# A change to a kernel

A Trainium2 kernel in raw Bass. Each change is traced through the code before it is run; then its result is given, and at the end why.

## The inputs

From the reference program:

~~~python
D_MODEL = 1024
BATCH = 1
SEQ = 512
DEPTH = 1
CHUNK = 64
POOL_WIDTH = D_MODEL // 2
POOL_GROUPS = 4
POOL_GROUP_DIM = POOL_WIDTH // POOL_GROUPS
POOL_WINDOWS = (2, 4, 8, 16)
CONV_WIDTH = D_MODEL // 2
CONV_K = 31
D_FF = 4 * D_MODEL
IN_COLS = POOL_WIDTH + 2 * CONV_WIDTH + 2 * D_MODEL
EPS = 1e-6
DEPTH_2 = 2
N_A_LAYERS = DEPTH_2 // 2
N_B_LAYERS = DEPTH_2 - N_A_LAYERS
A_HEADS = 8
A_DK = 128
A_DV = 128
A_CONV = 4
A_CHUNK = 64
A_QK = A_HEADS * A_DK
A_V = A_HEADS * A_DV
A_IN = 2 * A_QK + 2 * A_V + 2 * A_HEADS
B_HEADS = 16
B_KV_HEADS = 4
B_GROUP = B_HEADS // B_KV_HEADS
B_DH = 64
B_WINDOW = 128
B_BLOCK = 128
FFN_DIM = 2816
FFN_CONV = 3
_drawn_inputs = setup_inputs
def setup_inputs(seed=0):
    out = dict(first_inputs(seed))
    for name, value in second_inputs(seed + 1).items():
        if name != "x":
            out[name + "_2"] = value
    return out
def setup_inputs(seed=0):
    import zlib
    import numpy as np
    out = dict(_drawn_inputs(seed))
    spreads = {}
    factors = {'conv_ln_b': 5.376,
     'a_onorm_2': 3.128,
     'kv_norm_2': 4.917,
     'kv_b_2': 5.575,
     'b_norm_2': 8.0,
     'b_b_q_2': 8.0,
     'b_b_o_2': 14.699,
     'f_conv_b_2': 4.492,
     'b_sinks_2': 8.0}
    for name, (base, spread) in spreads.items():
        noise = np.random.default_rng([zlib.crc32(name.encode()), seed]).standard_normal(out[name].shape)
        drawn = base * np.exp(spread * noise) if base else spread * noise
        out[name] = __import__('jax').numpy.asarray(drawn.astype(out[name].dtype))
    for name, factor in factors.items():
        out[name] = (out[name] * factor).astype(out[name].dtype)
    return out
~~~

## The kernel

This version passes the check below. Parts that the changes do not touch are left out, as marked.

~~~python
from contextlib import ExitStack
import numpy as np
import concourse.bass as bass
from concourse import mybir
from concourse.alu_op_type import AluOpType as ALU
ACT = mybir.ActivationFunctionType
F32 = mybir.dt.float32
F32R = mybir.dt.float32r
# ... lines 9 to 14 stand in the diff
CONV_K = 31
FPAD = 2
APAD = 3
HEADS = 8
SLOTS = 4
# ... lines 20 to 26 left out
U_BRANCH = U_GATE + 16
U_WO = U_BRANCH + 8
U_MLP = U_WO + 8
# ... lines 30 to 32 left out
MID_GROUPS = (8, 8, 6)
U_KV = U_FFN0 + sum(2 * g + 8 for g in MID_GROUPS)
U_Q = U_KV + 4
U_BO = U_Q + 8
U_FFN1 = U_BO + 8
# ... lines 38 to 60 left out
def build(nc, io):
    with ExitStack() as ctx:
        def sb(name, cols, dt=F32):
            return ctx.enter_context(nc.sbuf_tensor(name, [P, cols], dt))
# ... lines 65 to 84 stand in the diff
            if tag in NORMS and kind in KINDS:
                return "norm_" + kind, NORMS[tag][KINDS[kind]]
            if tag in ("f0", "f1") and kind in FFN_STEPS:
                return "ffn_" + kind, FFN_STEPS[kind] if tag == "f1" else 0
            return name, 0
        def S(name):
            name = shared(name)[0]
            if name not in sems:
                sems[name] = ctx.enter_context(nc.semaphore(name))
            return sems[name]
        X = sb("X", KT * T)
        pairA = (sb("A_hi", KT * T, F32R), sb("A_lo", KT * T, F32R))
        pairB = (sb("B_hi", KT * T, F32R), sb("B_lo", KT * T, F32R))
        Y = sb("Y", KT * T)
        raw = sb("w_raw", SLOTS * 1024)
        w_hi = sb("w_hi", SLOTS * 1024, F32R)
        w_lo = sb("w_lo", SLOTS * 1024, F32R)
        par = sb("par", NPAR)
        half = sb("half", 8 + 96 + 22 * 3 + 22)
        cst = sb("cst", NCONST)
        ones = sb("ones", P)
        mhalf = sb("mhalf", 2 * NCH)
        R = sb("R", T)
        SQ = sb("SQ", 2 * T)
        SS = sb("SS", T)
        tok = sb("tok", 64)
# ... lines 111 to 113 left out
        rowp, tailw = small[:, 0:48], small[:, 48:48 + KT * 16]
        pw = (sb("pw_hi", 512, F32R), sb("pw_lo", 512, F32R))
        ps = [ctx.enter_context(nc.psum_tensor(f"ps{b}", [P, 512], F32)) for b in range(8)]
        def par_col(name, k=0):
            c = _cols[name][0] + k
            return par[:, c:c + 1] if isinstance(c, int) else par[:, bass.ds(c, 1)]
        def tile(buf, m, n=1):
            return buf[:, m * T:(m + n) * T] if isinstance(m, int) else buf[:, bass.ds(m * T, n * T)]
        ident = cst[:, C_ID:C_ID + P]
        tri = cst[:, C_TRI:C_TRI + P]
        TW = (pw[0][:, 0:KT * 16], pw[1][:, 0:KT * 16])
# ... lines 125 to 154 left out
        def count(name, n):
            return n + CREDIT.get(name, 0) + shared(name)[1]
# ... lines 157 to 159 left out
        def rnd(base, i):
            assert base % SLOTS == 0
            return base // SLOTS + i
# ... lines 163 to 186 left out
        def unit_wait(pe, r, s):
            pe.wait_ge(S(f"w_hi{s}"), count(f"w_hi{s}", r + 1))
            pe.wait_ge(S(f"w_lo{s}"), count(f"w_lo{s}", r + 1))
            pe.wait_ge(S(f"evac{(s + 2) % SLOTS}"), count(f"evac{(s + 2) % SLOTS}", r + 1 if s >= 2 else r))
        def blocks(pe, bank, s, pair, first, n, at=0, wait=None):
            for k in range(n):
# ... lines 193 to 195 left out
                hi, lo = tile(pair[0], first + k), tile(pair[1], first + k)
# ... lines 197 to 200 left out
        def part_blocks(pe, bank, s, pair, first, end, total=KT, wait=None):
            for k in range(first, end):
                if wait:
                    wait(k)
                c = slice(s * 1024 + k * P, s * 1024 + (k + 1) * P)
                hi, lo = tile(pair[0], k), tile(pair[1], k)
                pe.matmul(ps[bank][:], w_hi[:, c], hi, start=k == 0, stop=False)
                pe.matmul(ps[bank][:], w_hi[:, c], lo, start=False, stop=False)
                last = pe.matmul(ps[bank][:], w_lo[:, c], hi, start=False, stop=k == total - 1)
            return last
        def two_units(pe, r, pair, wait, late, n=KT):
# ... lines 212 to 275 left out
        def open_late(pe, r, pair, tag, spare, late=2):
# ... lines 277 to 289 left out
        def unit(pe, r, s, pair, n=KT, wait=None):
            unit_wait(pe, r, s)
            blocks(pe, s % 2, s, pair, 0, n, wait=wait).then_inc(S(f"unit_done{s}"), 1)
        def evac_wait(eng, r, s):
            eng.wait_ge(S(f"unit_done{s}"), count(f"unit_done{s}", r + 1))
# ... lines 295 to 329 left out
        def first_sum_squares(dve):
            for m in range(1, KT):
                dve.wait_ge(S("n0_sq"), count("n0_sq", m + 1))
                if m > 1:
# ... lines 334 to 349 stand in the diff
                                           in1=tile(pair[0], m).bitcast(F32), op0=ALU.mult, op1=ALU.subtract)\
                .then_inc(S(tag + "_lo"), 1)
        def sum_squares(pool, tag, n):
            for m in range(1, n - (tag in POST)):
                pool.wait_ge(S(tag + "_sq"), count(tag + "_sq", m + 1))
                if m > 1:
# ... lines 356 to 371 stand in the diff
            for c in range(NCH):
                last = pe.matmul(ps[bank][:, c:c + 1], SS[:, c * P:(c + 1) * P], ones[:, 0:1],
                                 start=c == 0, stop=c == NCH - 1)
            last.then_inc(S(tag + "_sum"), 1)
        def token_mean(dve, tag, bank, n):
# ... lines 377 to 404 stand in the diff
        def pair_wait(tag):
            def wait(pe):
                def at(k):
                    pe.wait_ge(S(tag + "_hi"), count(tag + "_hi", k + 1))
# ... lines 409 to 745 left out
        def conv_dve(dve, h, k, step, bank=None):
# ... lines 747 to 779 left out
        def delta_dve(dve, h, more):
# ... lines 781 to 862 left out
            for c in range(NCH):
                dve.wait_ge(S("d_pv"), at("d_pv", c + 1))
                v.tensor_copy(VN[c % 2], ps[3 + 4 * (c % 2)][:, 0:P]).then_inc(S("d_vn"), 1)
                if c < NCH - 1:
                    dve.wait_ge(S("d_ps"), at("d_ps", c + 1))
                    add = ps[2][:, (c % 2 + 1) * P:(c % 2 + 2) * P]
# ... lines 869 to 915 left out
        def evacuate(dve, r, k, out, scalar, in1, op1=ALU.mult, op0=ALU.mult, bank=None):
            evac_wait(dve, r, k)
            return nc.vector.scalar_tensor_tensor(out=out, in0=ps[k % 2 if bank is None else bank][:], scalar=scalar, in1=in1,
                                                  op0=op0, op1=op1).then_inc(S(f"evac{k}"), 1)
        def residual_act(act, base, tag, g, pair, end=False, opened=False, led=0):
            for i in range(2):
                for k in range(SLOTS):
                    m, r = 4 * i + k, rnd(base, i)
                    if opened and m < LEAD:
                        ahead(act, split_hi, r, k + LEAD)
                    elif led == 1:
                        if m < KT - 1 - LEAD * end:
# ... lines 928 to 933 stand in the diff
                            .then_inc(S(tag + "_hi"), 1)
                    square(act, tag, m, tile(X, m))
        def residual_dve(dve, base, tag, g, pair, bias=None, end=False, opened=False, led=0, banks=(0, 1, 0, 1)):
            for i in range(2):
                for k in range(SLOTS):
# ... lines 939 to 944 stand in the diff
                        ahead(dve, split_lo, r, k + 1)
                    if opened and m < LEAD:
                        ahead(dve, split_lo, r, k + LEAD)
                    if g and m:
                        norm_lo(dve, tag, g, pair, m - 1)
# ... lines 950 to 956 left out
        def ffn_bases(base):
            first = 0
            for n in MID_GROUPS:
                yield base, base + 2 * n, first, n
                base, first = base + 2 * n + 8, first + n
        def hidden_rounds(eng, base, first, n, one_round, opened=1):
# ... lines 963 to 968 left out
        def hidden_segment(pe, r, s, pair, first, end, n, wait=None, fresh=False):
            if first == 0:
                pe.wait_ge(S(f"w_hi{s}"), count(f"w_hi{s}", r + 1))
                pe.wait_ge(S(f"w_lo{s}"), count(f"w_lo{s}", r + 1))
                if not fresh:
                    pe.wait_ge(S(f"evac{s}"), count(f"evac{s}", r))
            last = part_blocks(pe, FBANK[s], s, pair, first, end, n, wait)
            if end == n:
                last.then_inc(S(f"unit_done{s}"), 1)
        def down_pe(pe, base, pair, wait, n, closing):
            for s in range(3):
                hidden_segment(pe, rnd(base, 0), s, pair, 0, n - 2, n, wait)
            for s in range(3):
                hidden_segment(pe, rnd(base, 0), s, pair, n - 2, n, n, wait)
# ... lines 983 to 991 stand in the diff
            t = f"f{L}"
            for up, down, first, n in ffn_bases(base):
# ... lines 994 to 1006 left out
        def ffn_act(act, L, base, mid, ntag, next_tag, next_g, next_pair, end=False):
            t = f"f{L}"
            for up, down, first, n in ffn_bases(base):
                def one_round(i, begin):
                    for k in range(SLOTS):
# ... lines 1012 to 1019 left out
                        q, side = first + 2 * i + k // 2, k % 2
# ... lines 1021 to 1045 left out
        def ffn_dve(dve, L, base, mid, ntag, next_tag, next_g, next_pair, end=False):
# ... lines 1047 to 1049 left out
            v.tensor_scalar(half[:, 104:170], par[:, c:c + 66], 0.5, None, ALU.mult).then_inc(S(t + "_half"), 1)
            v.tensor_scalar(half[:, 170:192], par[:, b:b + 22], 0.5, None, ALU.mult).then_inc(S(t + "_half"), 1)
# ... lines 1052 to 1059 left out
            for up, down, first, n in ffn_bases(base):
                def one_round(i, begin):
                    for k in range(SLOTS):
# ... lines 1063 to 1066 left out
                        q, side = first + 2 * i + k // 2, k % 2
# ... lines 1068 to 1278 left out
        def attention_dve(dve):
# ... lines 1280 to 1309 left out
            def scored(t, n):
# ... lines 1311 to 1313 left out
                lo = 0 if n else P
# ... lines 1315 to 1373 left out
        def second_block_pe(pe):
            wait_na = pair_wait("na")(pe)
            for k in range(KT):
# ... lines 1377 to 1381 left out
                hi, lo = tile(pairA[0], k), tile(pairA[1], k)
# ... lines 1383 to 1410 left out
            for s in range(2, SLOTS):
                pe.wait_ge(S(f"evac{s}"), count(f"evac{s}", rnd(U_DELTA, 0) + 1))
            token_major_kq(pe, head_count(0))
            part_blocks(pe, 0, 0, pairA, 4, KT).then_inc(S("unit_done0"), 1)
# ... lines 1415 to 1419 left out
            for s in range(SLOTS):
                part_blocks(pe, open_bank(s, 4), s, pairB, KT - 1, KT, wait=o_wait(pe)).then_inc(S(f"unit_done{s}"), 1)
            for s in range(SLOTS):
                (unit_after_opening if s < 2 else unit)(pe, rnd(U_AOUT, 1), s, pairB)
# ... lines 1424 to 1437 stand in the diff
            norm_row(act, "na")
            act.wait_ge(S("g_z"), count("g_z", 1))
            a.activation(Z2, Z1, ACT.Exp, scale=-1.0).then_inc(S("g_act"), 1)
            a.activation(BETA, BETA, ACT.Tanh, scale=0.5).then_inc(S("g_act"), 1)
# ... lines 1442 to 1447 left out
            a.activation(DT, ps[2][:], ACT.Copy).then_inc(S("d_gb"), 16)
# ... lines 1449 to 1470 left out
        def second_block_dve(dve):
# ... lines 1472 to 1524 left out
            v.tensor_tensor(EKD, ps[6][:, 128:128 + HC], NGC, ALU.add).then_inc(S("ekd_sub"), 1)
# ... lines 1526 to 1531 left out
            delta_dve(dve, HEADS - 1, False)
            residual_dve(dve, U_AOUT, "nf0", "f_norm0", pairA, opened=True)
# ... lines 1534 to 1544 stand in the diff
            token_rsqrt(pool, "na")
            with pool.Fori(0, HEADS - 1) as h:
                delta_pool(pool, h, True)
            delta_pool(pool, HEADS - 1, False)
            sum_squares(pool, "nf0", KT)
            token_rsqrt(pool, "nf0")
# ... lines 1551 to 1555 left out
                    pool.wait_ge(S("s_n"), count("s_n", 8 * (m - 4) + 8))
                split_lo_pool(pool, rnd(U_Q, m // SLOTS), m % SLOTS)
            sum_squares(pool, "n_f1", KT)
# ... lines 1559 to 1565 stand in the diff
            for q in range(SLOTS):
                sp.dma_start(tile(X, 2 * q, 2), io["xT"][:, 2 * q * T:2 * (q + 1) * T]).then_inc(S(f"x_in{q}"), 16)
                sp.dma_start(raw[:, q * 1024:(q + 1) * 1024], io["ws"][q]).then_inc(S(f"raw_in{q}"), 16)
            sp.dma_start(cst[:], io["cst"]).then_inc(S("cst_in"), 16)
            sp.dma_start(rowp, io["row"].broadcast_to([P, 48])).then_inc(S("row_in"), 16)
            sp.dma_start(tailw, io["tail"]).then_inc(S("row_in"), 16)
            sp.dma_start(pwraw, io["pw"]).then_inc(S("pw_in"), 16)
            with sp.Fori(1, U_END // SLOTS) as r:
                for s in range(SLOTS):
                    sp.wait_ge(S(f"w_lo{s}"), count(f"w_lo{s}", r))
# ... lines 1576 to 1585 stand in the diff
            pe.wait_ge(S("const"), count("const", 2))
            keep_warm(pe, 19)
            def glu_round(i, first):
                if first:
                    open_loaded(pe, rnd(U_GLU, i), pairA, "n0", 6)
# ... lines 1591 to 1600 left out
            def mix(g):
# ... lines 1602 to 1605 left out
                hi, lo = tile(pairB[0], g), tile(pairB[1], g)
# ... lines 1607 to 1627 left out
            for s in range(SLOTS):
# ... lines 1629 to 1632 left out
                elif s == 1:
                    pe.wait_ge(S("ln_rt"), count("ln_rt", 1))
                    spread(pe, tok[:, NCH:2 * NCH], 7).then_inc(S("ln_row"), 1)
                branch(s, 1, 4).then_inc(S(f"unit_done{s}"), 1)
            for s in range(SLOTS):
                unit_wait(pe, rnd(U_BRANCH, 1), s)
                branch(s, 0, 0, pair_wait("ln")(pe))
                branch(s, 1, 0).then_inc(S(f"unit_done{s}"), 1)
            two_units(pe, rnd(U_WO, 0), pairA, pair_wait("br")(pe), 2)
# ... lines 1642 to 1649 stand in the diff
                    open_by_tile(pe, rnd(U_MLP, 0), pairA, "n1", 6)
                for i in range(1 if first else 0, 2):
                    for s in range(SLOTS):
                        (unit_after_opening if first and s < 2 else unit)(pe, rnd(U_MLP, g * 4 + i), s, pairA)
                def wait_mid(k):
                    pe.wait_ge(S("mlp_hi"), count("mlp_hi", g * 8 + k + 1))
                    pe.wait_ge(S("mlp_lo"), count("mlp_lo", g * 8 + k + 1))
                two_units(pe, rnd(U_MLP, g * 4 + 2), pairB, wait_mid, 2)
                for i in range(2):
                    for s in range(0 if i else 2, SLOTS - (last and i)):
                        unit(pe, rnd(U_MLP, g * 4 + 2 + i), s, pairB)
            mlp_group(0, True)
# ... lines 1662 to 1669 stand in the diff
        def _(act):
            act.wait_ge(S("const"), count("const", 2))
            nc.scalar.activation(SS[:, 0:1], ones[:, 0:1], ACT.Copy)
# ... lines 1673 to 1685 left out
            def conv_first(j):
# ... lines 1687 to 1689 left out
                nc.scalar.activation(ps[4 + j][:], VP[:, j * VPW + CONV_K - 1:j * VPW + CONV_K - 1 + T], ACT.Identity,
                                     scale=par_col("conv_w", j * CONV_K + CONV_K - 1), bias=par_col("conv_b", j))\
# ... lines 1692 to 1709 left out
            def mixed_hi(g):
                act.wait_ge(S("mix_done"), count("mix_done", g + 1))
                nc.scalar.activation(tile(pairB[0], 4 + g), ps[2 + g % 2][:], ACT.Copy,
                                     scale=par_col("pool_scale", g)).then_inc(S("mixed_hi"), 1)
# ... lines 1714 to 1733 left out
            for j in range(4):
# ... lines 1735 to 1737 left out
                nc.scalar.activation(TG[:, (j % 2) * T:(j % 2 + 1) * T], tile(CV, j), ACT.Identity,
                                     scale=half[:, j:j + 1], bias=half[:, 4 + j:5 + j]).then_inc(S("ln_y"), 1)
# ... lines 1740 to 1754 left out
            act.dma_start(X[:], io["xT"]).then_inc(S("x_back"), 16)
            act.wait_ge(S("br_lo"), count("br_lo", 8))
            for i in range(2):
                for k in range(SLOTS):
# ... lines 1759 to 1776 stand in the diff
                for i in range(2):
                    for k in range(SLOTS):
                        r = rnd(U_MLP, g * 4 + i)
                        opened = first and i == 0
                        if not opened:
                            ahead(act, split_hi, r, k)
                        n = g * 8 + 4 * i + k
                        evac_wait(act, r, k)
                        act.wait_ge(S("mlp_sq"), count("mlp_sq", n - 1))
                        bank = open_bank(k, 6) if opened else k % 2
                        nc.scalar.activation(TG[:, (k % 2) * T:(k % 2 + 1) * T], ps[bank][:], ACT.Relu)\
                            .then_inc(S(f"evac{k}"), 1)
                        act.wait_ge(S("mlp_sq"), count("mlp_sq", n + 1))
                        nc.scalar.activation(tile(pairB[0], 4 * i + k), MS[:, (k % 2) * T:(k % 2 + 1) * T], ACT.Copy)\
                            .then_inc(S("mlp_hi"), 1)
# ... lines 1792 to 1798 stand in the diff
            with act.Fori(1, 3) as g:
                mlp_group(g, False, False)
            mlp_group(3, False, True)
            second_block_act(act)
        @block.vector
        def _(dve):
# ... lines 1805 to 1807 left out
            v.memset(ones[:], 1.0).then_inc(S("const"), 1)
            v.memset(mhalf[:, 0:NCH], -0.5)
            v.memset(mhalf[:, NCH:2 * NCH], 0.5).then_inc(S("const"), 1)
# ... lines 1811 to 1842 left out
            def conv_tap(n):
# ... lines 1844 to 1849 left out
                end = t == CONV_K - 2
# ... lines 1851 to 1863 left out
            v.tensor_tensor(pw[1][:], pwraw, pw[0][:].bitcast(F32), ALU.subtract).then_inc(S("pw_lo"), 1)
# ... lines 1865 to 1937 left out
            for k in range(SLOTS):
                r = rnd(U_BRANCH, 1)
                evac_wait(dve, r, k)
                for half_, (bank, name) in enumerate(((k % 2, "br_part"), (k % 2 + 2, f"evac{k}"))):
                    m = 2 * k + half_
                    v.scalar_tensor_tensor(out=[VA, TH][half_], in0=tile(SG, 8 + m), scalar=1.0, in1=ps[bank][:],
                                           op0=ALU.add, op1=ALU.mult).then_inc(S(name), 1)
                dve.wait_ge(S("br_part"), count("br_part", 4 + k + 1))
                dve.wait_ge(S(f"evac{k}"), count(f"evac{k}", r + 1))
                for half_ in range(2):
# ... lines 1948 to 1950 left out
                    v.tensor_tensor(CTMP[:, half_ * T:(half_ + 1) * T], HS[m], [VA, TH][half_], ALU.add)\
                        .then_inc(S("br_sum"), 1)
                dve.wait_ge(S("br_sum"), count("br_sum", 2 * k + 2))
                if k in (1, 2):
                    ahead(dve, split_lo, r, k + 1)
# ... lines 1956 to 1983 stand in the diff
                            ahead(dve, split_lo, rnd(U_MLP, g * 4 + i), k)
                        n = g * 8 + 4 * i + k
                        dve.wait_ge(S(f"evac{k}"), count(f"evac{k}", rnd(U_MLP, g * 4 + i) + 1))
                        t = TG[:, (k % 2) * T:(k % 2 + 1) * T]
                        if not (first and 4 * i + k < 2):
                            dve.wait_ge(S("mlp_lo"), count("mlp_lo", n - 1))
                        v.tensor_tensor(MS[:, (k % 2) * T:(k % 2 + 1) * T], t, t, ALU.mult).then_inc(S("mlp_sq"), 1)
                for i in range(2):
                    for k in range(SLOTS):
# ... lines 1993 to 1998 stand in the diff
                        else:
                            v.tensor_tensor(tile(Y, m), ps[k % 2][:], tile(Y, m), ALU.add).then_inc(S(f"evac{k}"), 1)
# ... lines 2001 to 2016 stand in the diff
        def _(pool):
            g_ = nc.gpsimd
# ... lines 2019 to 2024 left out
            for g, window in enumerate(POOL_WINDOWS):
                u = UP[g]
                pool.wait_ge(S(f"evac{g}"), count(f"evac{g}", rnd(U_POOL, 0) + 1))
                pool.wait_ge(S("zeros"), count("zeros", 5))
                src, shift = u, 1
                while shift < window:
                    dst = PAB[step % 2]
                    lo = 2 * shift - 1
# ... lines 2033 to 2037 left out
                    src, shift = dst, 2 * shift
# ... lines 2039 to 2054 left out
            for u in POOL_SPLIT_UNITS:
                r, s = u // SLOTS, u % SLOTS
                pool.wait_ge(S(f"w_hi{s}"), count(f"w_hi{s}", r + 1))
                c = slice(s * 1024, (s + 1) * 1024)
                g_.tensor_tensor(w_lo[:, c], raw[:, c], w_hi[:, c].bitcast(F32), ALU.subtract)\
                    .then_inc(S(f"w_lo{s}"), 1)
            sum_squares(pool, "ln", 4)
            token_rsqrt(pool, "ln")
            def lo_part(tag, m, src, dst, ready=None):
                pool.wait_ge(S(tag + "_hi"), count(tag + "_hi", ready if ready is not None else m + 1))
                g_.tensor_tensor(tile(dst[1], m), src, tile(dst[0], m).bitcast(F32), ALU.subtract)\
                    .then_inc(S(tag + "_lo"), 1)
# ... lines 2067 to 2080 stand in the diff
    return b.transpose(1, 0, 2).reshape(P, n * P)
def _pack(inp):
    f = np.float32
# ... lines 2084 to 2115 left out
        first = 0
# ... lines 2117 to 2171 left out
    row = np.concatenate([inp["a_A_log_2"][0], inp["a_dt_bias_2"][0], inp["b_sinks_2"][0][heads], -slopes[heads]])
# ... lines 2173 to 2179 left out
def kernel(**inputs):
# ... lines 2181 to 2184 left out
    io = {k: nc.dram_tensor("d_" + k, v.shape, F32, kind="ExternalInput").ap() for k, v in packed.items()}
    io["out"] = nc.dram_tensor("d_out", (P, KT * T), F32, kind="ExternalOutput").ap()
# ... lines 2187 to 2190 left out
~~~

## The check

Each version is built for the chip and then run in the instruction-level simulator with its race detector on. The run must end, and the outputs must be finite and agree with the reference within bounds. A version can fail by a data race, a semaphore race, a deadlock, NaN or inf, wrong values, a read of memory that it has not written, or a refusal by the build. The simulator fills memory that was never written with NaN and refuses most reads of bytes that still belong to an earlier tile. The race detector takes semaphore waits and drains, with what follows from them, as order. Queue order serves between TensorE's matmuls and transposes, except in the row-tile case below; on another engine it does not order a compute instruction's write after an earlier compute instruction's read, whatever the distance. It also counts as data races, when nothing orders them, two engines on one PSUM bank and 32-partition quadrant, reads included; two matmuls from different row tiles of one tiling mode into one bank and quadrant; and two Pool instructions in which different Q7 cores both read or both write the same 16 partitions, the cores being counted from each operand's start partition. A wait on an engine's compute instruction covers its earlier compute instructions. Most reads of SBUF or PSUM bytes last written under another tensor's name are refused, padding included.

## Change 1, to the kernel above

~~~diff
--- before.py
+++ after.py
@@ -9,6 +9,7 @@
 P = 128
 T = 512
 NCH = T // P
+HT = T // 2
 D = 1024
 KT = D // P
 EPS = 1e-6
@@ -65,20 +66,23 @@
         sems = {}
         NORMS = {}
         POST = ("post0", "post1", "fin")
-        so_far = {"one": 0, "sq": 0, "ss": 0, "hi": 0, "row": 0}
+        so_far = {"one": 0, "sq": 0, "ss": 0, "hi": 0, "row": 0, "half": 0, "y": 0}
         for tag, squared, split in (("n0", 8, 8), ("ln", 4, 4), ("post0", 8, 0), ("n1", 8, 8), ("post1", 8, 0),
                                     ("na", 8, 8), ("nf0", 8, 8), ("kv", 8, 8), ("bn", 0, 8), ("n_f1", 8, 8),
                                     ("fin", 8, 0)):
             NORMS[tag] = dict(so_far)
             NORMS[tag]["R"] = so_far.get("R", 0)
-            so_far["one"] += squared > 0
-            so_far["row"] += squared > 0 and tag != "n1"
-            so_far["sq"] += squared
+            so_far["one"] += (squared > 0) + (tag in POST)
+            so_far["row"] += (squared > 0 and tag != "n1") + (tag in POST)
+            so_far["sq"] += squared + (tag in POST)
+            so_far["half"] += tag in POST
+            so_far["y"] += tag in POST and tag != "post0"
             so_far["ss"] += max(squared - (2 if tag in POST else 1), 0)
             so_far["hi"] += split
-            so_far["R"] = NORMS[tag]["R"] + (tag in ("n0", "na", "nf0", "kv", "n_f1"))
+            so_far["R"] = NORMS[tag]["R"] + (tag in ("n0", "na", "nf0", "kv", "n_f1")) \
+                + 2 * (tag in ("post0", "post1"))
         KINDS = {"hi": "hi", "lo": "hi", "sq": "sq", "ss": "ss", "sum": "one", "ms": "one", "rt": "one", "row": "row",
-                 "R": "R"}
+                 "R": "R", "half": "half", "y": "y"}
         FFN_STEPS = dict(half=2, pad=2, c0=44, tap=88, th=22, gate=22, prod=22, hi=22, lo=22)
         def shared(name):
             tag, _, kind = name.rpartition("_")
@@ -334,16 +338,36 @@
                     dve.wait_ge(S("n0_ss"), count("n0_ss", m - 1))
                 nc.vector.tensor_tensor(SS[:], FIRST_SQ[0] if m == 1 else SS[:], FIRST_SQ[m], ALU.add)\
                     .then_inc(S("n0_ss"), 1)
-        def norm_act(act, tag, g, pair, xready):
+        def norm_act(act, tag, g, pair, post, xtag):
+            def row_copy(side):
+                act.wait_ge(S(xtag), count(xtag, 2 * side + 2))
+                nc.scalar.activation(part_of(R, side), part_of(ps[POST_BANKS[post][2][side]], side), ACT.Copy)                    .then_inc(S(post + "_R"), 1)
             for m in range(KT):
-                xready(act, m)
-                nc.scalar.activation(tile(pair[0], m), tile(X, m), ACT.Copy, scale=par_col(g, m))\
-                    .then_inc(S(tag + "_hi"), 1)
+                if m == 0:
+                    act.wait_ge(S(xtag), count(xtag, 1))
+                    nc.scalar.activation(part_of(tile(pair[0], 0), 0), part_of(tile(X, 0), 0), ACT.Copy,
+                                         scale=par_col(g, 0))
+                    row_copy(0)
+                    act.wait_ge(S(xtag), count(xtag, 3))
+                    nc.scalar.activation(part_of(tile(pair[0], 0), 1), part_of(tile(X, 0), 1), ACT.Copy,
+                                         scale=par_col(g, 0)).then_inc(S(tag + "_hi"), 1)
+                    row_copy(1)
+                else:
+                    act.wait_ge(S(xtag), count(xtag, m + 3))
+                    nc.scalar.activation(tile(pair[0], m), tile(X, m), ACT.Copy, scale=par_col(g, m))\
+                        .then_inc(S(tag + "_hi"), 1)
                 square(act, tag, m, tile(X, m))
         def square(act, tag, m, src, scale=1.0):
             if m > 1:
                 act.wait_ge(S(tag + "_ss"), count(tag + "_ss", max(1, m - 2)))
             nc.scalar.activation(tile(SQ, m % 2), src, ACT.Square, scale=scale).then_inc(S(tag + "_sq"), 1)
+        def part_of(ap, side):
+            return ap[:, side * HT:(side + 1) * HT]
+        def square_part(act, tag, side, src, scale=1.0):
+            if side == 0:
+                act.wait_ge(S(tag + "_ss"), count(tag + "_ss", KT - 3))
+            nc.scalar.activation(part_of(tile(SQ, (KT - 1) % 2), side), src, ACT.Square, scale=scale)\
+                .then_inc(S(tag + "_sq"), 1)
         def norm_lo(dve, tag, g, pair, m):
             dve.wait_ge(S(tag + "_hi"), count(tag + "_hi", m + 1))
             nc.vector.scalar_tensor_tensor(out=tile(pair[1], m), in0=tile(X, m), scalar=par_col(g, m),
@@ -356,16 +380,16 @@
                     pool.wait_ge(S(tag + "_ss"), count(tag + "_ss", m - 1))
                 nc.gpsimd.tensor_tensor(SS[:], tile(SQ, 0) if m == 1 else SS[:], tile(SQ, m % 2), ALU.add)\
                     .then_inc(S(tag + "_ss"), 1)
-        def sums_early(pe, tag, n, bank):
-            pe.wait_ge(S(tag + "_ss"), count(tag + "_ss", n - 2))
-            for c in range(NCH):
-                pe.matmul(ps[bank][:, c:c + 1], SS[:, c * P:(c + 1) * P], ones[:, 0:1], start=c == 0, stop=False)
-        def sums_last(pe, tag, n, bank):
-            pe.wait_ge(S(tag + "_sq"), count(tag + "_sq", n))
-            last_sq = tile(SQ, (n - 1) % 2)
-            for c in range(NCH):
+        def sums_early(pe, tag, bank, side):
+            pe.wait_ge(S(tag + "_ss"), count(tag + "_ss", KT - 2))
+            for c in (2 * side, 2 * side + 1):
+                pe.matmul(ps[bank][:, c:c + 1], SS[:, c * P:(c + 1) * P], ones[:, 0:1], start=c % 2 == 0, stop=False)
+        def sums_last(pe, tag, bank, side):
+            pe.wait_ge(S(tag + "_sq"), count(tag + "_sq", KT + side))
+            last_sq = tile(SQ, (KT - 1) % 2)
+            for c in (2 * side, 2 * side + 1):
                 last = pe.matmul(ps[bank][:, c:c + 1], last_sq[:, c * P:(c + 1) * P], ones[:, 0:1],
-                                 start=False, stop=c == NCH - 1)
+                                 start=False, stop=c % 2 == 1)
             last.then_inc(S(tag + "_sum"), 1)
         def token_sums(pe, tag, n, bank):
             pe.wait_ge(S(tag + "_ss"), count(tag + "_ss", n - 1))
@@ -377,28 +401,57 @@
             dve.wait_ge(S(tag + "_sum"), count(tag + "_sum", 1))
             nc.vector.tensor_scalar(tok[:, 0:NCH], ps[bank][:, 0:NCH], 1.0 / n, EPS, ALU.mult, ALU.add)\
                 .then_inc(S(tag + "_ms"), 1)
+        def token_mean_part(dve, tag, n, side):
+            dve.wait_ge(S(tag + "_sum"), count(tag + "_sum", side + 1))
+            c = slice(2 * side, 2 * side + 2)
+            nc.vector.tensor_scalar(tok[:, c], ps[POST_BANKS[tag][1][side]][:, c], 1.0 / n, EPS, ALU.mult, ALU.add)\
+                .then_inc(S(tag + "_ms"), 1)
+        def token_rsqrt_parts(pool, tag):
+            for side in range(2):
+                pool.wait_ge(S(tag + "_ms"), count(tag + "_ms", side + 1))
+                nc.gpsimd.tensor_tensor(tok[:, NCH + 2 * side:NCH + 2 * side + 2], tok[:, 2 * side:2 * side + 2],
+                                        mhalf[:, 0:2], ALU.pow).then_inc(S(tag + "_rt"), 1)
         def token_rsqrt(pool, tag):
             pool.wait_ge(S(tag + "_ms"), count(tag + "_ms", 1))
             nc.gpsimd.tensor_tensor(tok[:, NCH:2 * NCH], tok[:, 0:NCH], mhalf[:, 0:NCH], ALU.pow)\
                 .then_inc(S(tag + "_rt"), 1)
-        def spread(pe, src, bank):
-            for c in range(NCH):
+        def spread(pe, src, bank, chunks=range(NCH)):
+            for c in chunks:
                 last = pe.transpose(ps[bank][:, c * P:(c + 1) * P], src[:, c:c + 1].broadcast_to([P, P]), ident)
             return last
-        def last_unit(pe, r, pair, tag, bank):
-            unit_wait(pe, r, SLOTS - 1)
-            part_blocks(pe, 1, SLOTS - 1, pair, 0, KT - 1)
-            sums_early(pe, tag, KT, bank)
-            part_blocks(pe, 1, SLOTS - 1, pair, KT - 1, KT).then_inc(S(f"unit_done{SLOTS - 1}"), 1)
+        def side_blocks(pe, bank, pair, side, first, end, n):
+            s = SLOTS - 1
+            for k in range(first, end):
+                c = slice(s * 1024 + k * P, s * 1024 + (k + 1) * P)
+                hi, lo = part_of(tile(pair[0], k), side), part_of(tile(pair[1], k), side)
+                out = part_of(ps[bank[side]], side)
+                pe.matmul(out, w_hi[:, c], hi, start=k == 0, stop=False)
+                pe.matmul(out, w_hi[:, c], lo, start=False, stop=False)
+                last = pe.matmul(out, w_lo[:, c], hi, start=False, stop=k == n - 1)
+            return last
+        POST_BANKS = {"post0": ((1, 6), (4, 2), (5, 7), 0), "post1": ((1, 6), (4, 2), (5, 7), 0),
+                      "fin": ((5, 1), (2, 0), (3, 7), 6)}
+        def last_unit(pe, pair, tag, n=KT):
+            out, sums = POST_BANKS[tag][:2]
+            side_blocks(pe, out, pair, 0, 0, n - 1, n)
+            sums_early(pe, tag, sums[0], 0)
+            side_blocks(pe, out, pair, 0, n - 1, n, n).then_inc(S(tag + "_half"), 1)
+            side_blocks(pe, out, pair, 1, 0, n // 2, n)
+            sums_last(pe, tag, sums[0], 0)
+            sums_early(pe, tag, sums[1], 1)
+            side_blocks(pe, out, pair, 1, n // 2, n, n).then_inc(S(f"unit_done{SLOTS - 1}"), 1)
         def keep_warm(pe, n, bank=2):
             for _ in range(n):
                 pe.matmul(ps[bank][:, 0:P], ones[:], ones[:], start=True, stop=True)
-        def norm_pe(pe, tag, n=KT, bank=2, idle=2):
+        def norm_pe(pe, tag):
+            sums, rows, idle = POST_BANKS[tag][1:]
+            pe.wait_ge(S(tag + "_rt"), count(tag + "_rt", 1))
+            spread(pe, tok[:, NCH:2 * NCH], rows[0], range(0, 2)).then_inc(S(tag + "_row"), 1)
             keep_warm(pe, 2, idle)
-            sums_last(pe, tag, n, bank)
+            sums_last(pe, tag, sums[1], 1)
             keep_warm(pe, 4, idle)
-            pe.wait_ge(S(tag + "_rt"), count(tag + "_rt", 1))
-            spread(pe, tok[:, NCH:2 * NCH], bank + 1).then_inc(S(tag + "_row"), 1)
+            pe.wait_ge(S(tag + "_rt"), count(tag + "_rt", 2))
+            spread(pe, tok[:, NCH:2 * NCH], rows[1], range(2, NCH)).then_inc(S(tag + "_row"), 1)
         def norm_row(act, tag, bank=2):
             act.wait_ge(S(tag + "_row"), count(tag + "_row", 1))
             nc.scalar.activation(R[:], ps[bank + 1][:], ACT.Copy).then_inc(S(tag + "_R"), 1)
@@ -928,6 +981,12 @@
                             ahead(act, split_hi, r, k + 1)
                     elif not (end and m >= KT - LEAD or opened and m < SLOTS or m < led):
                         ahead(act, split_hi, r, k)
+                    if end and m == KT - 1:
+                        act.wait_ge(S(tag + "_y"), count(tag + "_y", 1))
+                        square_part(act, tag, 0, part_of(tile(X, m), 0))
+                        act.wait_ge(S(f"evac{k}"), count(f"evac{k}", r + 1))
+                        square_part(act, tag, 1, part_of(tile(X, m), 1))
+                        continue
                     act.wait_ge(S(f"evac{k}"), count(f"evac{k}", r + 1))
                     if g:
                         nc.scalar.activation(tile(pair[0], m), tile(X, m), ACT.Copy, scale=par_col(g, m))\
@@ -939,6 +998,8 @@
                     m, r = 4 * i + k, rnd(base, i)
                     if led != 1 and not (end and m >= KT - LEAD or opened and m < SLOTS or m < led):
                         ahead(dve, split_lo, r, k)
+                    if end and m == KT - 1:
+                        return
                     evacuate(dve, r, k, tile(X, m), par_col(bias, m) if bias else 0.0, tile(X, m), ALU.add, ALU.add,
                              bank=open_bank(k, 4) if opened and i == 0 else banks[k])
                     if led == 1 and m < KT - 1 - LEAD * end:
@@ -983,9 +1044,10 @@
             hidden_segment(pe, rnd(base, 0), 3, pair, 0, n, n)
             for s in range(SLOTS):
                 if closing and s == SLOTS - 1:
-                    hidden_segment(pe, rnd(base, 1), s, pair, 0, n - 1, n)
-                    sums_early(pe, "fin", KT, 2)
-                    hidden_segment(pe, rnd(base, 1), s, pair, n - 1, n, n)
+                    pe.wait_ge(S(f"w_hi{s}"), count(f"w_hi{s}", rnd(base, 1) + 1))
+                    pe.wait_ge(S(f"w_lo{s}"), count(f"w_lo{s}", rnd(base, 1) + 1))
+                    pe.wait_ge(S(f"evac{s}"), count(f"evac{s}", rnd(base, 1)))
+                    last_unit(pe, pair, "fin", n)
                 else:
                     hidden_segment(pe, rnd(base, 1), s, pair, 0, n, n)
         def ffn_pe(pe, L, base, inpair, mid, ntag, end=False):
@@ -1424,14 +1486,14 @@
             ffn_pe(pe, 0, U_FFN0, pairA, pairB, "nf0")
             attention_pe(pe)
             ffn_pe(pe, 1, U_FFN1, pairB, pairA, "n_f1", end=True)
-            norm_pe(pe, "fin", idle=0)
+            norm_pe(pe, "fin")
         def second_block_act(act):
             a = nc.scalar
             act.wait_ge(S("row_in"), 32)
             a.activation(TW[0], tailw, ACT.Copy).then_inc(S("pw_hi"), 1)
             for k in range(2):
                 ahead(act, split_hi, rnd(U_DELTA, 0), k)
-            norm_act(act, "na", "a_norm", pairA, lambda e, m: e.wait_ge(S("x2"), count("x2", m + 1)))
+            norm_act(act, "na", "a_norm", pairA, "post1", "x2")
             for k in range(2, SLOTS):
                 ahead(act, split_hi, rnd(U_DELTA, 0), k)
             a.activation(NEA, rowp[:, 0:8], ACT.Exp).then_inc(S("g_act"), 1)
@@ -1534,11 +1596,25 @@
             ffn_dve(dve, 0, U_FFN0, pairB, "nf0", "kv", "kv_norm", pairA)
             attention_dve(dve)
             ffn_dve(dve, 1, U_FFN1, pairA, "n_f1", "fin", None, None, end=True)
-            token_mean(dve, "fin", 2, D)
-            dve.wait_ge(S("fin_row"), count("fin_row", 1))
-            dve.wait_ge(S("fin_sq"), count("fin_sq", 8))
-            for m in range(KT):
-                v.scalar_tensor_tensor(out=tile(X, m), in0=tile(X, m), scalar=par_col("final", m), in1=ps[3][:],
+            last_tile = tile(X, KT - 1)
+            fin_round = rnd(U_FFN1 + sum(2 * n + 8 for n in MID_GROUPS) - SLOTS, 0)
+            for side in range(2):
+                if side:
+                    evac_wait(dve, fin_round, SLOTS - 1)
+                else:
+                    dve.wait_ge(S("fin_half"), count("fin_half", 1))
+                v.tensor_tensor(part_of(last_tile, side), part_of(ps[POST_BANKS["fin"][0][side]], side), part_of(last_tile, side),
+                                ALU.add).then_inc(S(f"evac{SLOTS - 1}" if side else "fin_y"), 1)
+                if side == 0:
+                    token_mean_part(dve, "fin", D, 0)
+            dve.wait_ge(S("fin_sq"), count("fin_sq", KT + 1))
+            for side in range(2):
+                dve.wait_ge(S("fin_row"), count("fin_row", side + 1))
+                for m in range(KT):
+                    if side == 0 and m == 2:
+                        token_mean_part(dve, "fin", D, 1)
+                    x = part_of(tile(X, m), side)
+                    v.scalar_tensor_tensor(out=x, in0=x, scalar=par_col("final", m), in1=part_of(ps[POST_BANKS["fin"][2][side]], side),
                                            op0=ALU.mult, op1=ALU.mult).then_inc(S("final"), 1)
         def second_block_pool(pool):
             sum_squares(pool, "na", KT)
@@ -1559,7 +1635,7 @@
             token_rsqrt(pool, "n_f1")
             ffn_pool(pool, 1, U_FFN1, pairA)
             sum_squares(pool, "fin", KT)
-            token_rsqrt(pool, "fin")
+            token_rsqrt_parts(pool, "fin")
         @block.sync
         def _(sp):
             sp.dma_start(par[:], io["par"]).then_inc(S("par_in"), 16)
@@ -1576,10 +1652,13 @@
                     sp.dma_start(raw[:, s * 1024:(s + 1) * 1024],
                                  io["ws"][bass.ds(r * SLOTS + s, 1)].rearrange("a p n -> p (a n)"))\
                         .then_inc(S(f"raw_in{s}"), 16)
-            for m in range(0, KT, 2):
-                sp.wait_ge(S("final"), count("final", m + 2))
-                sp.dma_start(io["out"][:, m * T:(m + 2) * T], tile(X, m, 2)).then_inc(S("out"), 16)
-            sp.wait_ge(S("out"), 16 * (KT // 2))
+            for side in range(2):
+                for m in range(0, KT, 2):
+                    sp.wait_ge(S("final"), count("final", side * KT + m + 2))
+                    sp.dma_start(io["out"][:, m * T:(m + 2) * T].rearrange("p (m t) -> p m t", m=2)[:, :, side * HT:(side + 1) * HT],
+                                 tile(X, m, 2).rearrange("p (m t) -> p m t", m=2)[:, :, side * HT:(side + 1) * HT])\
+                        .then_inc(S("out"), 16)
+            sp.wait_ge(S("out"), 16 * KT)
         @block.tensor
         def _(pe):
             credit(pe, *(f"unit_done{s}" for s in range(SLOTS)))
@@ -1642,8 +1721,9 @@
             for i in range(2):
                 for s in range(0 if i else 2, SLOTS - i):
                     unit(pe, rnd(U_WO, i), s, pairA)
-            last_unit(pe, rnd(U_WO, 1), pairA, "post0", 4)
-            norm_pe(pe, "post0", bank=4)
+            unit_wait(pe, rnd(U_WO, 1), SLOTS - 1)
+            last_unit(pe, pairA, "post0")
+            norm_pe(pe, "post0")
             keep_warm(pe, 8)
             def mlp_group(g, first, last=False):
                 if first:
@@ -1662,8 +1742,9 @@
             with pe.Fori(1, 3) as g:
                 mlp_group(g, False)
             mlp_group(3, False, True)
-            last_unit(pe, rnd(U_MLP, 15), pairB, "post1", 4)
-            norm_pe(pe, "post1", bank=4)
+            unit_wait(pe, rnd(U_MLP, 15), SLOTS - 1)
+            last_unit(pe, pairB, "post1")
+            norm_pe(pe, "post1")
             keep_warm(pe, 8)
             second_block_pe(pe)
         @block.scalar
@@ -1759,18 +1840,25 @@
                     m = 4 * i + k
                     if m < KT - 1:
                         ahead(act, split_hi, rnd(U_WO, i), k)
+                    if m == KT - 1:
+                        act.wait_ge(S("post0_half"), count("post0_half", 1))
+                        for side in range(2):
+                            if side:
+                                evac_wait(act, rnd(U_WO, i), k)
+                            square_part(act, "post0", side, part_of(ps[POST_BANKS["post0"][0][side]], side), 0.5)
+                            last = nc.scalar.activation(part_of(tile(Y, m), side), part_of(ps[POST_BANKS["post0"][0][side]], side), ACT.Copy,
+                                                        scale=0.5)
+                        last.then_inc(S(f"evac{k}"), 1)
+                        continue
                     evac_wait(act, rnd(U_WO, i), k)
-                    if m == KT - 1:
-                        square(act, "post0", m, ps[k % 2][:], 0.5)
                     nc.scalar.activation(tile(Y, m), ps[k % 2][:], ACT.Copy, scale=0.5).then_inc(S(f"evac{k}"), 1)
-                    if m < KT - 1:
-                        act.wait_ge(S(f"evac{k}"), count(f"evac{k}", rnd(U_WO, i) + 1))
-                        square(act, "post0", m, tile(Y, m))
+                    act.wait_ge(S(f"evac{k}"), count(f"evac{k}", rnd(U_WO, i) + 1))
+                    square(act, "post0", m, tile(Y, m))
                     if m == KT - 2:
                         ahead(act, split_hi, rnd(U_WO, i), SLOTS - 1)
                         ahead(act, split_hi, rnd(U_MLP, 0), 0)
             ahead(act, split_hi, rnd(U_MLP, 0), 1)
-            norm_act(act, "n1", "mlp_pre", pairA, lambda e, m: e.wait_ge(S("x1"), count("x1", m + 1)))
+            norm_act(act, "n1", "mlp_pre", pairA, "post0", "x1")
             for k in range(2, SLOTS):
                 ahead(act, split_hi, rnd(U_MLP, 0), k)
             def mlp_group(g, first, last):
@@ -1792,7 +1880,12 @@
                 for i in range(2):
                     for k in range(SLOTS):
                         ahead(act, split_hi, rnd(U_MLP, g * 4 + 2 + i), k)
-                        if last:
+                        if last and 4 * i + k == KT - 1:
+                            act.wait_ge(S("post1_y"), count("post1_y", 1))
+                            square_part(act, "post1", 0, part_of(tile(Y, KT - 1), 0))
+                            act.wait_ge(S(f"evac{k}"), count(f"evac{k}", rnd(U_MLP, g * 4 + 2 + i) + 1))
+                            square_part(act, "post1", 1, part_of(tile(Y, KT - 1), 1))
+                        elif last:
                             act.wait_ge(S(f"evac{k}"), count(f"evac{k}", rnd(U_MLP, g * 4 + 2 + i) + 1))
                             square(act, "post1", 4 * i + k, tile(Y, 4 * i + k))
             mlp_group(0, True, False)
@@ -1956,28 +2049,42 @@
             for i in range(2):
                 for k in range(SLOTS):
                     ahead(dve, split_lo, rnd(U_WO, i), k)
-            def add_normed(tag, xtag, g, bank, next_tag, next_g):
-                dve.wait_ge(S(tag + "_row"), count(tag + "_row", 1))
-                for m in range(KT):
-                    t = ps[3 + 4 * (m % 2)][:]
-                    if m > 1:
-                        dve.wait_ge(S(xtag), count(xtag, m - 1))
-                    v.scalar_tensor_tensor(out=t, in0=tile(Y, m), scalar=par_col(g, m), in1=ps[bank][:],
+            def add_normed(tag, xtag, g, next_tag, next_g, mean):
+                def scaled(m, of, row):
+                    tmp = of(ps[3 + m % 2][:])
+                    v.scalar_tensor_tensor(out=tmp, in0=of(tile(Y, m)), scalar=par_col(g, m), in1=of(row[:]),
                                            op0=ALU.mult, op1=ALU.mult).then_inc(S(tag + "_t"), 1)
-                    if m:
-                        norm_lo(dve, next_tag, next_g, pairA, m - 1)
-                    dve.wait_ge(S(tag + "_t"), count(tag + "_t", m + 1))
-                    v.tensor_tensor(tile(X, m), tile(X, m), t, ALU.add).then_inc(S(xtag), 1)
+                    return tmp
+                def added(m, of, n, tmp):
+                    dve.wait_ge(S(tag + "_t"), count(tag + "_t", n))
+                    v.tensor_tensor(of(tile(X, m)), of(tile(X, m)), tmp, ALU.add).then_inc(S(xtag), 1)
+                for side in range(2):
+                    dve.wait_ge(S(tag + "_row"), count(tag + "_row", side + 1))
+                    for m in range(2):
+                        n = 2 * side + m + 1
+                        tmp = scaled(m, lambda ap: part_of(ap, side), ps[POST_BANKS[tag][2][side]])
+                        added(m, lambda ap: part_of(ap, side), n, tmp)
+                        if n == 1:
+                            mean(1)
+                norm_lo(dve, next_tag, next_g, pairA, 0)
+                dve.wait_ge(S(tag + "_R"), count(tag + "_R", 2))
+                for m in range(2, KT):
+                    dve.wait_ge(S(xtag), count(xtag, m + 1))
+                    tmp = scaled(m, lambda ap: ap, R)
+                    norm_lo(dve, next_tag, next_g, pairA, m - 1)
+                    added(m, lambda ap: ap, m + 3, tmp)
                 norm_lo(dve, next_tag, next_g, pairA, KT - 1)
+            def post0_mean(side):
+                token_mean_part(dve, "post0", D, side)
             ahead(dve, split_lo, rnd(U_MLP, 0), 0)
-            token_mean(dve, "post0", 4, D)
+            post0_mean(0)
             dve.wait_ge(S("x_back"), count("x_back", 16))
-            add_normed("post0", "x1", "mix_post", 5, "n1", "mlp_pre")
+            add_normed("post0", "x1", "mix_post", "n1", "mlp_pre", post0_mean)
             ahead(dve, split_lo, rnd(U_MLP, 0), 1)
             token_mean(dve, "n1", 2, D)
             for k in range(2, SLOTS):
                 ahead(dve, split_lo, rnd(U_MLP, 0), k)
-            def mlp_group(g, first):
+            def mlp_group(g, first, end=False):
                 for i in range(2):
                     for k in range(SLOTS):
                         if not (first and i == 0):
@@ -1993,6 +2100,8 @@
                         r = rnd(U_MLP, g * 4 + 2 + i)
                         m = 4 * i + k
                         ahead(dve, split_lo, r, k)
+                        if end and m == KT - 1:
+                            break
                         evac_wait(dve, r, k)
                         if first:
                             v.tensor_copy(tile(Y, m), ps[k % 2][:]).then_inc(S(f"evac{k}"), 1)
@@ -2001,16 +2110,30 @@
             mlp_group(0, True)
             with dve.Fori(1, 3) as g:
                 mlp_group(g, False)
-            mlp_group(3, False)
+            mlp_group(3, False, True)
+            def last_part(side):
+                if side:
+                    evac_wait(dve, rnd(U_MLP, 15), SLOTS - 1)
+                else:
+                    dve.wait_ge(S("post1_half"), count("post1_half", 1))
+                y = part_of(tile(Y, KT - 1), side)
+                v.tensor_tensor(y, part_of(ps[POST_BANKS["post1"][0][side]], side), y, ALU.add)\
+                    .then_inc(S(f"evac{SLOTS - 1}" if side else "post1_y"), 1)
+            def post1_mean(side):
+                dve.wait_ge(S("post1_sum"), count("post1_sum", side + 1))
+                c = slice(2 * side, 2 * side + 2)
+                v.scalar_tensor_tensor(out=tok[:, c], in0=ps[POST_BANKS["post1"][1][side]][:, c], scalar=1.0 / D,
+                                       in1=tok[:, 8 + 2 * side:10 + 2 * side], op0=ALU.mult, op1=ALU.add)\
+                    .then_inc(S("post1_ms"), 1)
+            last_part(0)
+            v.scalar_tensor_tensor(out=tok[:, 8:12], in0=tok[:, 0:NCH], scalar=EPS, in1=tok[:, 0:NCH],
+                                   op0=ALU.mult, op1=ALU.mult).then_inc(S("r_power"), 1)
             dve.wait_ge(S("pw_hi"), count("pw_hi", 2))
             v.tensor_tensor(TW[1], tailw, TW[0].bitcast(F32), ALU.subtract).then_inc(S("pw_lo"), 1)
-            v.scalar_tensor_tensor(out=tok[:, 8:12], in0=tok[:, 0:NCH], scalar=EPS, in1=tok[:, 0:NCH],
-                                   op0=ALU.mult, op1=ALU.mult).then_inc(S("r_power"), 1)
             dve.wait_ge(S("r_power"), count("r_power", 1))
-            dve.wait_ge(S("post1_sum"), count("post1_sum", 1))
-            v.scalar_tensor_tensor(out=tok[:, 0:NCH], in0=ps[4][:, 0:NCH], scalar=1.0 / D, in1=tok[:, 8:12],
-                                   op0=ALU.mult, op1=ALU.add).then_inc(S("post1_ms"), 1)
-            add_normed("post1", "x2", "mlp_post", 5, "na", "a_norm")
+            post1_mean(0)
+            last_part(1)
+            add_normed("post1", "x2", "mlp_post", "na", "a_norm", post1_mean)
             ahead(dve, split_lo, rnd(U_DELTA, 0), 0)
             second_block_dve(dve)
         @block.gpsimd
@@ -2067,14 +2190,14 @@
             for m in range(8):
                 lo_part("br", m, CTMP[:, (m % 2) * T:(m % 2 + 1) * T], pairA)
             sum_squares(pool, "post0", KT)
-            token_rsqrt(pool, "post0")
+            token_rsqrt_parts(pool, "post0")
             sum_squares(pool, "n1", KT)
             token_rsqrt(pool, "n1")
             with pool.Fori(0, 4) as g:
                 for m in range(8):
                     lo_part("mlp", m, MS[:, (m % 2) * T:(m % 2 + 1) * T], pairB, g * 8 + m + 1)
             sum_squares(pool, "post1", KT)
-            token_rsqrt(pool, "post1")
+            token_rsqrt_parts(pool, "post1")
             second_block_pool(pool)
 def _blocks(w, k0, n, m):
     b = w[k0 * P:(k0 + n) * P, m * P:(m + 1) * P].reshape(n, P, P)
~~~

### Trace

1. Hunks in order.
- HT=256.
- The NORMS offsets change: `one`, `row` and `sq` grow by one per POST tag, `half` and `y` are new, and `R` gains 2 for post0 and post1.
- `norm_act` now works on tile 0 by halves and copies the row into R.
- New helpers: `part_of` and `square_part`. `sums_early`, `sums_last`, the mean and the rsqrt become sided.
- `last_unit` writes two banks from POST_BANKS: post0/post1 out (1,6), sums (4,2), rows (5,7), idle 0; fin out (5,1), sums (2,0), rows (3,7), idle 6.
- `residual_act`, `residual_dve`, `down_pe` and the DVE tail for fin change, as do the output DMAs, the post0 ACT part, the post1 ACT/DVE part, `add_normed` (temporaries ps3/ps4) and the Pool rsqrt.

2. Do the shared counts agree with the increments? For each POST tag, sum, ms and rt fire twice, and `one` adds 1+1. Row fires twice, and `row` adds 2. Squares: m=0..6 give 7 and two halves give 9, matching 8+1. Pool `range(1, n - 1)` gives 6, matching `squared - 2`. Half fires once per tag. `y` fires for post1 and fin only, which is what `tag != "post0"` counts. R gets two from `row_copy`. Each shared semaphore keeps one incrementing engine: PE for half, DVE for y, ACT for R. The offsets hold.

3. Accumulation. `start=c % 2 == 0` on c=0 clears the sums bank's bits; column 1 then overwrites, and `sums_last` adds. Side 1 starts at c=2 in another bank. Between early and last only idle banks 0 (post) or 6 (fin) get `start=True`, and neither is a sums bank of that tag. In `side_blocks` the halves lie in different banks, so the k==0 start of side 1 cannot clear side 0. The Trainium skill's PSUM page says a start clears the whole bank, and the two-bank split respects that.

4. Is post0 free of a cycle? PE passes `unit_wait`, where w_hi3 comes from ACT at m=5 and w_lo3 from the DVE loop. It writes ps1 and waits ss≥6, which needs sq 7 from m=6. It then raises half. ACT squares ps1 (sq 8), and PE does half of side 1, then `sums_last` (sum 1). DVE mean gives ms 1, Pool gives rt 1. PE finishes ps6 and raises unit_done3, and ACT squares it (sq 9). PE takes rt 1, spreads row 1 and sends sum 2. DVE runs x1=1 and then `mean(1)`, giving ms 2, rt 2 and row 2. ACT's wait for x1≥3 needs only row 2, and sq 9 was issued before `norm_act`. It runs through.

5. Bank ownership there. ps1 was last read at slot 1; `unit_wait` for slot 3 waits evac1 of the same round. The ps0 idle matmuls follow rt 1, which follows sq 8, later on ACT than the slot 2 read. ps4: mean(0) reads it and `scaled(1)` writes it on the same engine; the chain ms, rt, row 1 lies between, so the write after read is ordered. ps2: `keep_warm(pe, 8)` writes it after the rt 2 wait, hence after mean(1). ps5 is read by DVE, then by ACT once x≥2, the add that follows the last DVE use. ps7 does the same at x≥4. The ACT/DVE read pair never overlaps.

6. `add_normed` by numbers. `_t` gives 1,2 on side 0, 3,4 on side 1, then m+3 (5 at m=2, 10 at m=7). x takes the same values. Reuse of ps3 at m=2 waits x≥3, which covers both m=0 halves. Reuse of ps4 at m=3 waits 4, covering both m=1 halves. m=4 waits 5, the add of m=2. m=7 waits 8, the add of m=5. ACT tile m waits m+3: tile 1 at 4, tile 7 at 10, matching the ten increments. `norm_lo(0)` waits hi 1, raised after both halves of tile 0. R is read only after `_R` is 2, and that wait also covers ACT's Y tile 7 copies, which were issued earlier.

7. Can the PE opening of n1 touch ps7 while `row_copy(1)` reads it? n1_hi 1 precedes that copy on ACT, so hi 1 does not cover it. The body of `open_by_tile` is left out. On DVE slot 3 is split only after `add_normed`, so only slots 0, 1 and 2 can start early. The earlier kernel used ps3 and ps7 as DVE temporaries through m=7, so a passing early opening cannot have been in ps7. The new temporary is ps4: whether slots 0, 1 and 2, or the early loop of `second_block_pe`, write ps4 stands in left-out lines. That stays an unseen risk; the printed lines show no such write.

8. SQ, SS and pair reuse. `square_part` side 0 waits ss≥5, which is Pool's m=5 read of SQ tile 1. Square m=1 of n1 comes after x≥4, row 2 and sum 2, so PE has read SQ tile 1. Pool rewrites SS only after n1_sq 2, later still. pairA tile 0 is rewritten after x≥1, hence row 1, which PE raises after all U_WO matmuls.

9. post1. The DVE group breaks at m=7 after its split. `last_part(0)` waits half. PE's evac1 wait of round 15 orders the older Y write. ACT waits y, squares side 0, then waits evac3 at round 15+1, raised by `last_part(1)`. r_power is waited before `post1_mean(0)` overwrites tok 0:2. `mean(1)` writes 2:4 while Pool reads 0:2, so the bytes are disjoint. `last_part(1)` comes after `post1_mean(0)`, whose sum 1 needs only sq 8, so there is no cycle. ps6 and ps7 were last read by ACT in the opening round, evacuated long before.

10. fin. 2·22+24=68, so `fin_round` is the last down round, and 68-4 is a multiple of 4. `residual_dve` returns before evac3, and DVE raises it at side 1. Bank 5 is written after evac3 of the previous round; FBANK is left out. Banks 1 and 0 are first written after ss≥6, which needs sq 7, hence the evacuations of m=4..6. In the side 0 loop, mean(1) at m=2 needs sq 9, and that was already waited for. Row 2 follows, so side 1 proceeds. X writes in place come after fin_sq 9, so after ACT's reads. tile 7's own writes are covered because ACT waited on y and evac3.

11. Output. `final` reaches 16; SP waits 2..8, then 10..16, and sends 256-column halves. DVE's side 1 writes touch other columns. Eight DMAs give 128 = 16·KT. Both rearranged views keep partitions in dim 0. The new tensor operands are PSUM or SBUF on ACT, DVE and PE; Pool touches only tok and mhalf. No DVE instruction here has two PSUM inputs, since `scaled` takes Y from SBUF and `added` takes X.

12. Weighing. The riskiest new access is the ps4 temporary after the sums bank read, closed against mean(0) by `dve.wait_ge(S(tag + "_row"), ...)`, with the ACT row copies closed by the x counts. What remains is hidden bank use in the early openings and in FBANK; a fault there would be a bank race. The printed lines point to a pass.

Verdict before the run: it passes the check (chance of passing: 78 in 100).

### Result

The version failed with a data race.

~~~text
RaceCondition: Single-core race (core 0)
WRITE(Y) without proper synchronization with prior op READ(Y) which is Activation instruction #297, but this WRITE is only synchronized with Activation instructions through #296.
Prior Instruction I-10655 : ACT Activation wait:S[norm_ss]>=28 out=[dt.float32@SQ_set+512:[[1024, 128], [1, 256]]] in=[dt.float32@Y_set+3584:[[4096, 128], [1, 256]], 0, 1, 0] func=ActivationFunctionType.Square  update:S[norm_sq]++1
Current Instruction I-13386 : DVE TensorTensor wait:S[norm_half]>=2 out=[dt.float32@Y_set+3584:[[4096, 128], [1, 256]]] in=[dt.float32@ps1_set:[[512, 128], [1, 256]], dt.float32@Y_set+3584:[[4096, 128], [1, 256]]] op=AluOpType.add  update:S[norm_y]++1
~~~

## Trying a fix

The message pairs a DVE write of the first 256 columns of Y tile 7, `last_part(0)` for post1, with an ACT Square of the same bytes that ran before it. The Square waits `norm_ss` at 28 = 23 + 5, so it is `square_part("post1", 0)`, which stands behind the wait for `post1_y` at 1. The change's `"y": "y"` in `KINDS` makes `shared` map every tag in `NORMS` with kind `y` to `norm_y`. The kernel already has `S("ln_y")`, raised by ACT in its loop over j. Those increments now land in `norm_y`, while `so_far["y"]` gives ln nothing, so the wait passes on them. `fin_y` at 2 has the same slip. A repair can separate the signals. Placing both on `x1`, which DVE alone raises in the printed lines, ten times, gives 11 and 12, returns `ln_y` to its own semaphore and adds no semaphore.

~~~diff
--- before.py
+++ after.py
@@ -67,5 +67,5 @@
         NORMS = {}
         POST = ("post0", "post1", "fin")
-        so_far = {"one": 0, "sq": 0, "ss": 0, "hi": 0, "row": 0, "half": 0, "y": 0}
+        so_far = {"one": 0, "sq": 0, "ss": 0, "hi": 0, "row": 0, "half": 0}
         for tag, squared, split in (("n0", 8, 8), ("ln", 4, 4), ("post0", 8, 0), ("n1", 8, 8), ("post1", 8, 0),
                                     ("na", 8, 8), ("nf0", 8, 8), ("kv", 8, 8), ("bn", 0, 8), ("n_f1", 8, 8),
@@ -77,5 +77,4 @@
             so_far["sq"] += squared + (tag in POST)
             so_far["half"] += tag in POST
-            so_far["y"] += tag in POST and tag != "post0"
             so_far["ss"] += max(squared - (2 if tag in POST else 1), 0)
             so_far["hi"] += split
@@ -83,7 +82,9 @@
                 + 2 * (tag in ("post0", "post1"))
         KINDS = {"hi": "hi", "lo": "hi", "sq": "sq", "ss": "ss", "sum": "one", "ms": "one", "rt": "one", "row": "row",
-                 "R": "R", "half": "half", "y": "y"}
+                 "R": "R", "half": "half"}
         FFN_STEPS = dict(half=2, pad=2, c0=44, tap=88, th=22, gate=22, prod=22, hi=22, lo=22)
         def shared(name):
+            if name in ("post1_y", "fin_y"):
+                return "x1", KT + 2 + (name == "fin_y")
             tag, _, kind = name.rpartition("_")
             if tag in NORMS and kind in KINDS:
~~~

ACT now squares the half tile only after `x1` reaches 11, which needs the add in `last_part(0)`; fin needs 12. The last printed wait on `x1` for the norm is 10, long before the eleventh increment, so no increment races it. A left-out increment of `x1` would break the counts, which is unlikely. The greater risk is a bank conflict later in post1, the opening of na or fin, none of which the failed run shows clean. A pass is more likely than not. Chance of passing: 72 in 100.

The patched version deadlocked.

~~~text
DeadlockException: Deadlock detected!
simulate(): machine quiescent with 46 timeline(s) still parked — deadlock:
  core 0 I-10657: parked on SemWait { wait: SyncWait { sync_type: semaphore, id: 138, ant_name: Some("evac3"), wait_mode: sem_ge_imm, wait_value: Some(28), wait_reg: None }, receive_overhead_ns: 8 }
  core 0 I-10659: parked on DeviceAcquire { device: Engine { engine: Activation, component: WAIT_STAGE }, role: OTHER, parts: DeviceParts { mask: 65535, mode: 0 } }
  core 0 I-10661: parked on DeviceAcquire { device: Engine { engine: Activation, component: WAIT_STAGE }, role: OTHER, parts: DeviceParts { mask: 65535, mode: 0 } }
  core 0 I-13389: parked on SemWait { wait: SyncWait { sync_type: semaphore, id: 139, ant_name: Some("pw_hi"), wait_mode: sem_ge_imm, wait_value: Some(2), wait_reg: None }, receive_overhead_ns: 7 }
[cut]
~~~

### A second try, on top of the first

The first fault is gone: ACT now passes the `post1_y` wait only after the half tile is written, and a deadlock that the early `ln_y` counts had hidden shows. The message, cut after four timelines, has I-10657 waiting for `evac3` at 28 and I-13389 waiting for `pw_hi` at 2. The first fits ACT's wait before `square_part("post1", 1)`. Its `evac3` comes from `last_part(1)` on DVE. DVE stops earlier, at the `pw_hi` wait in front of `TW[1]`, and the second `pw_hi` comes from the `TW[0]` activation in `second_block_act`, which ACT issues after that square. Each engine waits for the other. The change set this off by placing the `pw_hi` wait between `last_part(0)` and `last_part(1)`. A repair can raise `evac3` first; moving the wait and its subtraction behind `last_part(1)` keeps both halves.

~~~diff
--- before.py
+++ after.py
@@ -2130,9 +2130,9 @@
             v.scalar_tensor_tensor(out=tok[:, 8:12], in0=tok[:, 0:NCH], scalar=EPS, in1=tok[:, 0:NCH],
                                    op0=ALU.mult, op1=ALU.mult).then_inc(S("r_power"), 1)
-            dve.wait_ge(S("pw_hi"), count("pw_hi", 2))
-            v.tensor_tensor(TW[1], tailw, TW[0].bitcast(F32), ALU.subtract).then_inc(S("pw_lo"), 1)
             dve.wait_ge(S("r_power"), count("r_power", 1))
             post1_mean(0)
             last_part(1)
+            dve.wait_ge(S("pw_hi"), count("pw_hi", 2))
+            v.tensor_tensor(TW[1], tailw, TW[0].bitcast(F32), ALU.subtract).then_inc(S("pw_lo"), 1)
             add_normed("post1", "x2", "mlp_post", "na", "a_norm", post1_mean)
             ahead(dve, split_lo, rnd(U_DELTA, 0), 0)
~~~

`last_part(1)` now needs only PE's `unit_done3`, and `post1_mean(0)` only the sum that follows the eighth square, so `evac3` is raised, ACT takes the second square and reaches `TW[0]`, and DVE's `pw_hi` wait ends. No count changes and the moved subtraction touches neither `tok` nor the halves of Y. The remaining risk is what no run has yet reached: the opening of na beside `ps4` and `ps7`, and the fin banks next to the left-out `FBANK`. Chance of passing: 72 in 100.

The patched version passed the check.

The passing run confirms both cures under the simulator; the patched version was not run on a chip. The second try says that the early `ln_y` counts had hidden the deadlock, and that is wrong: with those counts ACT would still stop at `evac3` and DVE at `pw_hi`. The race report ended the first run before the deadlock could show. The race is closed at the post1 square and, through the same mapping, at fin. Only the second patch's move gives anything up: the `TW[1]` subtraction no longer stands between the two halves. The first patch relies on `x1` having no left-out increment, which the pass supports and does not prove line by line.

## Why change 1 failed

A wait for a count orders a reader behind its producer only if the count cannot be reached without that producer's increment or another that covers it, and two engines may not each wait for a step that the other issues only behind its own wait. Both rules come from the code and the runs. Before the change `ln_y` was its own semaphore, ACT squared Y tile 7 behind evac3, and DVE's `pw_hi` wait followed that whole add. A chip could square stale values and would then hang.

The trace in hindsight. Step 2 went wrong: "`y` fires for post1 and fin only" and "Each shared semaphore keeps one incrementing engine: PE for half, DVE for y". It checked the new users of the kind, not old names that the splitter would now match. The printed `.then_inc(S("ln_y"), 1)` on ACT, with `("ln", 4, 4)` in the tag list, shows the capture.

Step 9 then took "ACT waits y" as an order. Step 10 did the same for fin, where the count asks for 2 and four stale increments already stand.

Step 9 also concluded "there is no cycle" without placing `dve.wait_ge(S("pw_hi"), count("pw_hi", 2))`, so the printed code already showed the deadlock. The patched version has that wait behind `last_part(1)`. Step 12 was wrong to leave only hidden bank use as a risk and to say that the printed lines point to a pass.

Step 3 also says that only idle banks get `start=True` between early and last. The first matmul of side 1 in `side_blocks` starts there too, in bank 6 or 1. Neither is a sums bank of its tag, so this slip did no harm.

To carry over. When a change adds a suffix to a table that maps semaphore names onto shared ones, search all existing names for that suffix and count their increments. When it splits a producer step in two, check every wait left between the halves against what the other engine must finish first.
